# A change to a kernel

A Trainium2 kernel in raw Bass. Each change is traced through the code before it is run; then its result is given, and at the end why.

## The inputs

From the reference program:

~~~python
D_MODEL = 2048
BATCH = 1
SEQ = 256
DEPTH = 1
MIX_WIDTH = D_MODEL
DIFF_WIDTH = MIX_WIDTH // 2
MLA_WIDTH = MIX_WIDTH - DIFF_WIDTH
DIFF_HEAD_DIM = 64
DIFF_V_DIM = 2 * DIFF_HEAD_DIM
DIFF_HEADS = DIFF_WIDTH // DIFF_V_DIM
DIFF_ROT_DIM = DIFF_HEAD_DIM // 4
ROPE_THETA = 500000.0
LAMBDA_INIT_STD = 0.1
MLA_V_DIM = 128
MLA_HEADS = MLA_WIDTH // MLA_V_DIM
MLA_NOPE_DIM = 128
MLA_ROPE_DIM = 64
MLA_ROPE_THETA = 10000.0
Q_LORA_RANK = D_MODEL // 4
KV_LORA_RANK = D_MODEL // 8
D_FF = 4 * D_MODEL
Q_BLOCK = 128
NORM_EPS = 1e-6
N_MOD = 6
DIFF_Q_COLS = DIFF_HEADS * 2 * DIFF_HEAD_DIM
DIFF_K_COLS = DIFF_HEADS * 2 * DIFF_HEAD_DIM
DIFF_V_COLS = DIFF_HEADS * DIFF_V_DIM
IN_COLS = DIFF_Q_COLS + DIFF_K_COLS + DIFF_V_COLS + Q_LORA_RANK + KV_LORA_RANK + MLA_ROPE_DIM
FOX_HEADS = 8
FOX_HEAD_DIM = 128
FOX_WIDTH = FOX_HEADS * FOX_HEAD_DIM
NSA_HEADS = 8
NSA_KV_GROUPS = 2
NSA_HPG = NSA_HEADS // NSA_KV_GROUPS
NSA_QK_DIM = 192
NSA_V_DIM = 128
CMP_BLOCK = 32
def setup_inputs(seed=0):
    out = dict(first_inputs(seed))
    for name, value in second_inputs(seed + 1).items():
        if name != "x":
            out[name + "_2"] = value
    return out
def setup_inputs(seed=0):
    import zlib
    import numpy as np
    out = dict(_drawn_inputs(seed))
    spreads = {}
    factors = {'g_norm_mix': 8.0,
     'lambda_q1': 200.0,
     'lambda_k1': 64.0,
     'lambda_q2': 8.0,
     'lambda_k2': 8.0,
     'g_diff_sub': 6.597,
     'g_q_a': 8.0,
     'g_kv_a': 8.0,
     'g_norm_ffn': 3.283,
     'norm_attn_2': 5.527,
     'fox_f_bias_2': 64.0,
     'fox_q_gain_2': 8.0,
     'fox_k_gain_2': 8.0,
     'nsa_q_gain_2': 8.0,
     'nsa_kc_gain_2': 8.0,
     'nsa_ks_gain_2': 8.0,
     'nsa_kw_gain_2': 8.0,
     'cmp_pe_k_2': 8.0,
     'cmp_pe_v_2': 42.794,
     'norm_ffn_2': 4.033}
    for name, (base, spread) in spreads.items():
        noise = np.random.default_rng([zlib.crc32(name.encode()), seed]).standard_normal(out[name].shape)
        drawn = base * np.exp(spread * noise) if base else spread * noise
        out[name] = __import__('jax').numpy.asarray(drawn.astype(out[name].dtype))
    for name, factor in factors.items():
        out[name] = (out[name] * factor).astype(out[name].dtype)
    return out
~~~

## The kernel

This version passes the check below. Parts that the changes do not touch are left out, as marked.

~~~python
from contextlib import ExitStack
import numpy as np
import concourse.bass as bass
from concourse import mybir
F32 = mybir.dt.float32
F32R = mybir.dt.float32r
I32 = mybir.dt.int32
U8 = mybir.dt.uint8
ACT = mybir.ActivationFunctionType
ALU = mybir.AluOpType
AX = mybir.AxisListType.X
P = 128
D = 2048
KD = D // P
T = 256
NT = T // P
CW = 512
# ... lines 18 to 20 left out
HEADS = 8
DIFF_W = 1024
Q_LORA, KV_LORA, ROPE_M, ROPE_D = 512, 256, 64, 16
IN1 = 3 * DIFF_W + Q_LORA + KV_LORA + ROPE_M
# ... lines 25 to 30 left out
HALF1 = FF1 // 2
FOX_W = 1024
# ... lines 33 to 37 left out
GB0 = GA0 + D
GROUPS, HPG = 2, 4
CMP, STRIDE, NB, HID = 32, 16, 15, 256
ROWS = GROUPS * NB
FOX_SCALE = 128.0 ** -0.5
# ... lines 43 to 48 stand in the diff
PI_IN = 3.1415925
class At:
    def __init__(self, k, m=0, i=0):
        self.k, self.m, self.i = k, m, i
    def __add__(self, d):
        return At(self.k + d, self.m, self.i)
    def times(self, f, base=0):
        return At(self.k * f + base, self.m * f, self.i)
    def slot(self, ring):
        assert self.m % ring == 0
        return self.k % ring
    def round(self, ring):
        return At(self.k // ring, self.m // ring, self.i)
    def val(self, d=0):
        return self.i * self.m + (self.k + d) if self.m else self.k + d
    def known(self):
        return self.m == 0
# ... lines 66 to 89 left out
def build(nc, A, out):
    ctx = ExitStack()
    with ctx:
        sems = {}
        def S(name):
            if name not in sems:
                sems[name] = ctx.enter_context(nc.semaphore(name))
            return sems[name]
        def sb(name, shape, dt=F32):
            return ctx.enter_context(nc.sbuf_tensor(name, shape, dt))
        ident = sb("ident", [P, P])
        upper = sb("upper", [P, P])
        ones = sb("ones", [P, P])
        vecA = sb("vecA", [P, P])
        vecB = sb("vecB", [P, 72])
        modT = sb("modT", [P, 96])
# ... lines 106 to 123 left out
        h_hi = sb("h_hi", [P, KD, T], F32R)
        h_lo = sb("h_lo", [P, KD, T], F32R)
        used = []
        def place(name, shape, dt, kib):
            size = int(np.prod(shape[1:])) * 4
            with ExitStack() as s:
                if kib:
                    s.enter_context(nc.sbuf_tensor(name + "_under", [P, int(kib * 1024)], U8))
# ... lines 132 to 138 stand in the diff
        pos_i = place("pos_i", [P, NT], I32, 17)
        pos_f = place("pos_f", [P, NT], F32, 17.125)
# ... lines 141 to 149 left out
        proj = place("proj", [P, NT, IN1], F32, 28)
# ... lines 151 to 153 left out
        dqT = place("dqT", [P, HEADS, T], F32, 59)
        dkT = place("dkT", [P, HEADS, T], F32, 67)
        o_tok = place("o_tok", [P, NT, DIFF_W], F32, 28)
        osq = place("osq", [P, NT, DIFF_W], F32, 75)
# ... lines 158 to 173 stand in the diff
        gtmp = [place(f"gtmp{b}", [P, CW], F32, 68 + 2 * b) for b in range(2)]
        gfin = [place(f"gfin{c}", [P, CW], F32, kib) for c, kib in enumerate((64, 66, 72, 82))]
# ... lines 176 to 222 left out
        acc = [ctx.enter_context(nc.psum_tensor(f"acc{b}", [P, NT, CW], F32)) for b in range(2)]
        tp = [ctx.enter_context(nc.psum_tensor(f"tp{b}", [P, CW], F32)) for b in range(2)]
# ... lines 225 to 242 left out
        for nk in ([KD] * 8 + [4] * 3 + [2] * 4 + [KD] * 4 + ([KD] * 8 + [32] * 4) * 2 + [KD] * 7 + [KD] * 7
                   + [KD] * 3 + [KD, 8, KD, 8] * 4 + [KD] * 4
                   + [KD] * (2 * GRP2[0]) + [4 * GRP2[0]] * 4 + [KD] * (2 * GRP2[1]) + [4 * GRP2[1]] * 4):
# ... lines 246 to 263 left out
        tp_full = [S(f"tp_full{b}") for b in range(2)]
        tp_free = [S(f"tp_free{b}") for b in range(2)]
# ... lines 266 to 278 left out
        def load_chunk(ring, w, row0, col, width, nk, h, L, between=None):
# ... lines 280 to 303 left out
        def act_halves(act, nk, width, h, L, after=None, macs=0):
# ... lines 305 to 310 left out
        def dve_halves(dve, nk, width, h, L, after=None, macs=0, mac=None):
            nh = -(-nk // 2)
# ... lines 313 to 320 left out
        def pe_halves(pe, nk, width, h, a, st_hi, st_lo, before=None, after=None):
# ... lines 322 to 338 left out
        def pe_transposes(pe, use, blocks):
            b, r = use.slot(2), use.round(2)
            if not r.known() or r.k:
                pe.wait_ge(tp_free[b], r.val())
# ... lines 343 to 345 left out
            last.then_inc(tp_full[b], 1)
        def uses_before(upto, b):
            return (upto + 1 - b) // 2
        def tp_wait(eng, use):
            eng.wait_ge(tp_full[use.slot(2)], use.round(2).val(1))
            return tp[use.slot(2)], tp_free[use.slot(2)]
        block = ctx.enter_context(nc.Block())
        @block.sync
        def _(sp):
            n = Counts()
            ring = Ring(sp)
# ... lines 357 to 363 stand in the diff
                nonlocal macs_so_far
# ... lines 365 to 368 left out
            def weights(w, chunks, nk, row0=0, col0=0, uniform=None, widths={}, macs=0):
                nonlocal macs_so_far
                nh, nl = -(-nk // 2), -(-nk // 4) + macs
                where = mac_after(nk, macs)
                def chunk(c):
                    def between(q, L):
                        if q in where:
                            ada(c.times(macs, macs_so_far) + where.index(q), L)
                            return True
                    load_chunk(ring, w, row0, c.times(CW, col0).val(), widths.get(c.k, CW) if c.known() else CW, nk,
                               c.times(nh, n.half), c.times(nl, n.load), between)
                chunk_loop(sp, chunks, chunks if uniform is None else uniform, chunk,
                           lambda i: ring.enter(i, {lo_done.name: 2 * nh, mac_done.name: 2 * macs}), ring.leave)
# ... lines 382 to 396 stand in the diff
            assert macs_so_far == 6 * KD
            w2 = A["w_in_2"][0]
            weights(w2, 7, KD, uniform=6, widths={6: HEADS})
            weights(w2, 7, KD, col0=NSA0, uniform=6, widths={6: NSA_W - 6 * CW})
            w1k = A["cmp_w1_k_2"][0].rearrange("(l d) h -> d l h", d=QH)
            w1v = A["cmp_w1_v_2"][0].rearrange("(l d) h -> d l h", d=P)
# ... lines 403 to 443 left out
        def _(pool):
# ... lines 445 to 463 left out
            for lo, width, base in ((0, P, 0), (P, T, P)):
                for tile, fill in ((dist, NEG), (cmask, -NEG)):
                    last = nc.gpsimd.affine_select(out=tile[:, lo:lo + width], in_=tile[:, lo:lo + width],
                                                   pattern=[[-1, width]], compare_op=ALU.is_ge, fill=fill, base=base,
# ... lines 468 to 473 stand in the diff
            link(nc.gpsimd.memset(maskc[:], 1.0))
# ... lines 475 to 478 left out
            pool.sem_inc(S("cmp_masks"), 1)
        @block.scalar
        def _(act):
            n = Counts()
            link = Chain(act, S("act_order"))
            act.dma_start(rowsA[0:96, :], A["b_ada"][0].rearrange("(r c) -> r c", c=P)).then_inc(S("rowsA_loaded"), 16)
            act.dma_start(rowsA[96:112, :], A["c"][0].rearrange("(r c) -> r c", c=P)).then_inc(S("rowsA_loaded"), 16)
            act.dma_start(rowsA[112:128, :], A["g_norm_mix"][0].rearrange("(r c) -> r c", c=P)).then_inc(
# ... lines 487 to 489 left out
            for t, vec in enumerate(("lambda_q1", "lambda_k1", "lambda_q2", "lambda_k2")):
                act.dma_start(lams[:, t, :], A[vec].partition_broadcast(P).rearrange("p a b -> p (a b)")).then_inc(
# ... lines 492 to 531 left out
            def scaled(tag, chunks):
                for c in chunks:
                    cols = slice(c * CW, (c + 1) * CW)
# ... lines 535 to 572 left out
            def weights(chunks, nk, drain, uniform=None, widths={}, first=None, late=None, macs=0, leave_last=False,
                        during={}):
                nh, nl = -(-nk // 2), -(-nk // 4) + macs
                def chunk(c):
                    def after(j):
                        if c.known() and c.k == 0:
                            if first:
                                first(j)
                        elif j == min(1, nh - 1):
                            drain(c + -1)
                        elif j == 3 and late:
                            late(c + -1)
                        if c.known() and c.k in during:
                            during[c.k](j)
                    act_halves(act, nk, widths.get(c.k, CW) if c.known() else CW, c.times(nh, n.half),
                               c.times(nl, n.load), after, macs)
                chunk_loop(act, chunks, chunks if uniform is None else uniform, chunk)
                if not leave_last:
                    drain(At(chunks - 1))
                    if late:
                        late(At(chunks - 1))
                n.half += nh * chunks
                n.load += nl * chunks
                n.acc += chunks
            def copy_out(dst, nk, widths={}, rstd=None):
                nh, half0, acc0 = -(-nk // 2), n.half, n.acc
# ... lines 599 to 626 left out
            nc.scalar.activation(lsq[:], proj[:, :, LAT0:LAT0 + Q_LORA + KV_LORA], ACT.Square).then_inc(
# ... lines 628 to 630 left out
            for p in range(3):
                bank, free = tp_wait(act, At(use + p))
                if p >= 2:
                    act.wait_ge(S("lat_ready"), p - 1)
                for kk in range(2):
                    k = 2 * p + kk
                    g = gain("g_q_a", k) if k < 4 else gain("g_kv_a", k - 4)
                    last = nc.scalar.activation(pd[1][:, p % 2, kk, :], bank[:, kk * T:(kk + 1) * T], ACT.Copy, scale=g)
                last.then_inc(free, 1)
            use += 3
            for u in range(8):
                if (use + u) % 2 == 0:
                    bank, free = tp_wait(act, At(use + u))
# ... lines 644 to 650 stand in the diff
                    for c in range(2):
                        for t in range(NT):
# ... lines 653 to 656 left out
                if i >= 1:
                    h = i - 1
                    bank, free = tp_wait(act, At(use + h))
                    if h >= 2:
                        act.wait_ge(S("diff_pv"), h - 1)
                    nc.scalar.activation(pdT[h % 2][:].rearrange("p a b -> p (a b)"), bank[:], ACT.Copy).then_inc(free, 1)
# ... lines 663 to 673 left out
            for u in range(4):
                bank, free = tp_wait(act, At(use + u))
# ... lines 676 to 680 left out
            for u in range(12):
                if (use + u) % 2 == 0:
                    bank, free = tp_wait(act, At(use + u))
                    g = u // 4
                    dst, parts, scale = ((qnT, P, MLA_SCALE), (qrT, 64, MLA_SCALE), (knT, P, 1.0))[g]
                    nc.scalar.activation(dst[0:parts, 2 * (u % 4):2 * (u % 4) + 2, :].rearrange("p a b -> p (a b)"),
# ... lines 687 to 692 stand in the diff
                    for t in range(NT):
                        k = 2 * i + t
# ... lines 695 to 700 stand in the diff
                    if h >= 2:
                        act.wait_ge(S("mla_pv"), h - 1)
                    nc.scalar.activation(pmT[h % 2][:].rearrange("p a b -> p (a b)"), bank[:], ACT.Copy).then_inc(free, 1)
# ... lines 704 to 718 stand in the diff
                if 1 <= j < 5:
                    o1_piece(j + 3)
            def squares_of_x1(c):
# ... lines 722 to 728 stand in the diff
                if not (c.known() and c.k == 0):
                    tp_wait(act, c.times(2, ff_use - 1))
                a = c + ff_acc
                nc.scalar.activation(relu[:], acc[a.slot(2)][:], ACT.Relu).then_inc(acc_free[a.slot(2)], 2)
            def f_hi_out(c):
                for b in range(2):
                    bank, _ = tp_wait(act, c.times(2, ff_use + b))
                    nc.scalar.activation(f_hi[:, bass.ds(c.times(4).val(2 * b), 2), :],
                                         bank[:].rearrange("p (a b) -> p a b", a=2), ACT.Copy).then_inc(
                                             S("f_hi_done"), 1)
            for part in range(2):
                ff_use, ff_half, ff_acc = use + 8 * (part == 0), n.half, n.acc
                weights(8, KD, relu_drain, late=f_hi_out, macs=0 if part else 2, leave_last=True, first=first_chunk(
# ... lines 742 to 748 stand in the diff
                    elif j == 3:
                        f_hi_out(At(7))
                    elif j == 4 and part == 1:
# ... lines 752 to 759 stand in the diff
                def mix2_squares(c):
# ... lines 761 to 763 left out
                def during_next(c):
# ... lines 765 to 770 left out
                            mix2_piece(2 * c + (j - 10) // 2)
# ... lines 772 to 777 stand in the diff
                elif j == 3:
# ... lines 779 to 791 left out
            def fox_turned(u):
                bank, free = tp_wait(act, At(fox_use + u))
# ... lines 794 to 796 left out
            def square_part(j):
                if 2 <= j < 6:
# ... lines 799 to 801 left out
                    t, cols = j % 2, slice((j - 2) // 2 * FOX_W, ((j - 2) // 2 + 1) * FOX_W)
# ... lines 803 to 1060 left out
        def _(dve):
# ... lines 1062 to 1066 left out
            def scaled(tag, chunks):
                for c in chunks:
                    cols = slice(c * CW, (c + 1) * CW)
                    V.tensor_scalar(xs[:, 1, cols], x[:, 1, cols], stat[:, 7:8], None, ALU.mult).then_inc(
                        S(tag + "_xs1"), 1)
            def norm(tag):
                dve.wait_ge(S(tag + "_sumsq"), 4)
                token_sums(stat[:, 0:2], 0)
                V.tensor_scalar(stat[:, 2:4], stat[:, 0:2], 1.0 / D, EPS, ALU.mult, ALU.add).then_inc(S(tag + "_var"), 1)
                dve.wait_ge(S(tag + "_std"), 1)
                link(V.reciprocal(stat[:, 6:8], stat[:, 4:6]))
                dve.sem_inc(S(tag + "_rstd"), 1)
                scaled(tag, range(2))
            bank, free = tp_wait(dve, At(0))
            V.tensor_copy(vecA[:], bank[:, 0:P]).then_inc(free, 1)
            dve.wait_ge(free, 1)
            dve.sem_inc(S("vec_made"), 1)
            dve.wait_ge(S("c_sigmoid"), 1)
# ... lines 1085 to 1096 stand in the diff
                    V.scalar_tensor_tensor(a[:], w, c_k, a[:], ALU.mult, ALU.add).then_inc(S("mac_done"), 1)
            def one_mac():
                nonlocal macs_so_far
# ... lines 1100 to 1105 left out
            def mod_column(g, use):
                bank, free = tp_wait(dve, At(use))
                link(V.tensor_tensor(modT[:, g * KD:(g + 1) * KD], bank[:, 0:KD], vecA[:, g * KD:(g + 1) * KD], ALU.add))
                dve.sem_inc(free, 1)
            def norm_scale(k, m, g):
                link(V.scalar_tensor_tensor(gmod[:, k * KD:(k + 1) * KD], modT[:, m:m + KD], 1.0, g, ALU.add, ALU.mult))
                dve.sem_inc(S("mod_made"), 1)
# ... lines 1113 to 1183 left out
            def weights(chunks, nk, drain, uniform=None, widths={}, first=None, late=None, macs=0, leave_last=False,
                        during={}):
                nonlocal macs_so_far
                nh, nl = -(-nk // 2), -(-nk // 4) + macs
                def chunk(c):
                    def after(j):
                        if c.known() and c.k == 0:
                            if first:
                                first(j)
                        elif j == min(1, nh - 1):
                            drain(c + -1)
                        elif j == 3 and late:
                            late(c + -1)
                        if c.known() and c.k in during:
                            during[c.k](j)
                    dve_halves(dve, nk, widths.get(c.k, CW) if c.known() else CW, c.times(nh, n.half),
                               c.times(nl, n.load), after, macs, lambda o, L: mac(c.times(macs, macs_so_far) + o, L))
                chunk_loop(dve, chunks, chunks if uniform is None else uniform, chunk)
                if not leave_last:
                    drain(At(chunks - 1))
                    if late:
                        late(At(chunks - 1))
                n.half += nh * chunks
                n.load += nl * chunks
                n.acc += chunks
                macs_so_far += macs * chunks
            def copy_out(dst, nk, widths={}, rstd=None):
                nh, half0, acc0 = -(-nk // 2), n.half, n.acc
# ... lines 1212 to 1247 left out
            def rope_early(j):
# ... lines 1249 to 1252 left out
                if j in (3, 5):
                    lo = 0 if j == 3 else DIFF_W
                    rope(proj[:, :, lo:lo + DIFF_W].rearrange("p t (h d) -> p t h d", d=64), ROPE_D // 2, cosd, sind, 16, rt)
            w7 = {7: IN1 - 7 * CW}
            use = 4
            weights(8, KD, copy_out(proj, KD, w7), uniform=6, widths=w7, macs=2, during={6: rope_early},
# ... lines 1259 to 1265 stand in the diff
                link(V.tensor_reduce(stat[:, 2 * k:2 * k + 2], lsq[:, :, lo:lo + width], AX, ALU.add))
                link(V.tensor_scalar(stat[:, 2 * k:2 * k + 2], stat[:, 2 * k:2 * k + 2], 1.0 / width, EPS,
                                     ALU.mult, ALU.add))
            dve.sem_inc(S("lat_var"), 1)
            kr = proj[:, :, IN1 - ROPE_M:IN1].rearrange("p t (h d) -> p t h d", h=1)
# ... lines 1271 to 1277 left out
            dve.sem_inc(S("lat_normed"), 1)
            for p in range(3):
                u = At(use + p)
                dve.wait_ge(tp_free[u.slot(2)], u.round(2).val(1))
                split_sbuf(pd[1][:, p % 2], c_hi[:, 2 * p:2 * p + 2, :], c_lo[:, 2 * p:2 * p + 2, :], S("lat_ready"))
            use += 3
            for u in range(8):
                if (use + u) % 2 == 1:
                    bank, free = tp_wait(dve, At(use + u))
                    dst, scale = (dqT, DIFF_SCALE) if u < 4 else (dkT, 1.0)
# ... lines 1288 to 1296 stand in the diff
                    dve.wait_ge(S("diff_exp"), i)
# ... lines 1298 to 1327 left out
            def o_variance(j):
                link(V.tensor_scalar(rcp[:, 0:16], rcp[:, 0:16], 1.0 / P, EPS, ALU.mult, ALU.add))
                dve.sem_inc(S("o_var"), 1)
# ... lines 1331 to 1336 left out
                                ALU.mult).then_inc(S("o_normed"), 1)
# ... lines 1338 to 1348 stand in the diff
                    dst, parts, scale = ((qnT, P, MLA_SCALE), (qrT, 64, MLA_SCALE), (knT, P, 1.0))[u // 4]
# ... lines 1350 to 1352 left out
            o1_piece = split_piece(oT, h_hi, h_lo, "o1")
            for i in range(HEADS + 2):
# ... lines 1355 to 1370 left out
                if i >= 2:
# ... lines 1372 to 1388 stand in the diff
                        gate_there(use)
                    dve.wait_ge(half_used, c.times(nh, half0).val(nh))
# ... lines 1391 to 1397 stand in the diff
                        last = V.tensor_tensor(x[:, t, cols], x[:, t, cols], gtmp[t][:], ALU.add)
                    last.then_inc(ready, 1)
                return drain
# ... lines 1401 to 1410 stand in the diff
            ffc = 0
            def square_drain(c):
                a = c + ff_acc
                dve.wait_ge(acc_free[a.slot(2)], a.round(2).times(2).val(2))
                V.tensor_tensor(relu[:], relu[:], relu[:], ALU.mult).then_inc(S("relu_squared"), 1)
            def f_lo_out(c):
                r = c + ffc
                for b in range(2):
                    dve.wait_ge(S("f_hi_done"), r.times(2).val(b + 1))
                    cols, u = bass.ds(c.times(4).val(2 * b), 2), c.times(2, ff_use + b)
                    V.tensor_tensor(f_lo[:, cols, :], tp[u.slot(2)][:].rearrange("p (a b) -> p a b", a=2),
                                    f_hi[:, cols, :].bitcast(F32), ALU.subtract).then_inc(tp_free[u.slot(2)], 1)
            for part in range(2):
                ff_use, ff_acc = use + 8 * (part == 0), n.acc
                during_ff1 = (first_chunk(lambda: norm("ff"), modulated("ff", use), lambda: scaled("ff", range(2, 4))) if part == 0 else
                              lambda j: x_drain(At(3)) if j == 1 else None)
                weights(8, KD, square_drain, late=f_lo_out, macs=0 if part else 2, leave_last=True, first=during_ff1)
                use = ff_use + 16
                def during_ff2(j):
                    if j == 1:
# ... lines 1431 to 1443 stand in the diff
                    cols = slice(c * CW, (c + 1) * CW)
                    for t in range(NT):
                        last = V.tensor_tensor(x[:, t, cols], x[:, t, cols], gfin[c][:], ALU.mult)
# ... lines 1447 to 1455 left out
                weights(4, HALF1 // P, x_drain, first=during_ff2, leave_last=True, uniform=0,
# ... lines 1457 to 1485 left out
            def finish_x3(j):
                if 2 <= j < 6:
                    t, cols = j % 2, slice((j - 2) // 2 * (D // 2), ((j - 2) // 2 + 1) * (D // 2))
# ... lines 1489 to 1497 left out
            def head_sums(j):
                if 4 <= j < 8:
                    dve.wait_ge(S("fox_squares"), j - 3)
                    t, part = j % 2, (j - 4) // 2
# ... lines 1502 to 1504 left out
            def during_v(j):
# ... lines 1506 to 1511 left out
                if 2 <= j < 6:
                    t, part = j % 2, (j - 2) // 2
# ... lines 1514 to 1814 left out
            for g, size in enumerate(GRP2):
# ... lines 1816 to 1864 left out
                x_drain = add_to_x(4 * size, S("y_ready") if last_group else None)
# ... lines 1866 to 1868 left out
        def _(pe):
            n = Counts()
            MM, TR = nc.tensor.matmul, pe_transposes
# ... lines 1872 to 1877 left out
            def ada_sum(g, use):
                a, u = acc_ada[g], At(use)
                b = u.slot(2)
                pe.wait_ge(tp_free[b], u.round(2).val())
                pe.wait_ge(S("mac_done"), (g + 1) * KD)
                for k in range(KD):
                    last = MM(tp[b][:, k:k + 1], a[:, k * P:(k + 1) * P], ones[:, 0:1], start=True, stop=True)
                last.then_inc(tp_full[b], 1)
# ... lines 1886 to 1904 left out
            def prepared(tag):
                return (lambda j: pe.wait_ge(S(tag + "_ready"), j + 1)), None
# ... lines 1907 to 1918 left out
            def weights(chunks, nk, st_hi, st_lo, uniform=None, widths={}, first=(None, None), late=None, during={}):
                nh = -(-nk // 2)
                def chunk(c):
                    is_first = c.known() and c.k == 0
                    def after(j):
                        if is_first:
                            if first[1]:
                                first[1](j)
                        elif j == 1 and late:
                            late(c + -1)
                        if c.known() and c.k in during:
                            during[c.k](j)
                    before = first[0] if is_first else None
                    pe_halves(pe, nk, widths.get(c.k, CW) if c.known() else CW, c.times(nh, n.half), c + n.acc,
                              st_hi, st_lo, before, after)
                chunk_loop(pe, chunks, chunks if uniform is None else uniform, chunk)
                n.half += nh * chunks
                n.acc += chunks
# ... lines 1937 to 1942 left out
            for p in range(3):
                TR(pe, At(use + p), grid(proj, LAT0 + 2 * p * P))
            use += 3
# ... lines 1946 to 1953 stand in the diff
                if i < HEADS:
# ... lines 1955 to 1966 left out
                if i >= 2:
                    h = i - 2
                    u = At(use + h)
                    pe.wait_ge(tp_free[u.slot(2)], u.round(2).val(1))
# ... lines 1971 to 1980 left out
            pe.wait_ge(S("o_normed"), NT)
# ... lines 1982 to 1989 stand in the diff
                step = (QH, QH, T)[u // 4]
# ... lines 1991 to 2001 stand in the diff
                        pe.wait_ge(S("mla_exp"), i - 1)
                    for t in range(NT):
                        dst = acc[i % 2][:, 0, t * T:(t + 1) * T]
# ... lines 2005 to 2010 stand in the diff
                    TR(pe, At(use + h), grid(pm[h % 2], 0))
                if i >= 2:
                    h = i - 2
                    u = At(use + h)
                    pe.wait_ge(tp_free[u.slot(2)], u.round(2).val(1))
                    if h >= 2:
                        pe.wait_ge(S("mla_o"), h - 1)
                    for kk in range(2):
                        last = MM(sc[h % 2][:, 0:T], kv_tok[:, kk, h * T + P:(h + 1) * T], pmT[h % 2][:, kk, :],
# ... lines 2020 to 2040 stand in the diff
            def turn_relu(c):
                r = c + ffc
                pe.wait_ge(S("relu_squared"), r.val(1))
                for b in range(2):
                    TR(pe, c.times(2, ff_use + b), grid(relu, 2 * b * P))
            def wait_hidden(upto):
                for b in range(2):
                    pe.wait_ge(tp_free[b], uses_before(upto, b))
            for part in range(2):
                ff_use = use + 8 if part == 0 else use
                weights(8, KD, h_hi, h_lo, late=turn_relu, first=modulated("ff", use) if part == 0 else (None, None))
                use = ff_use + 16
                all_split = use
                def before(j):
                    if j in (0, HALF1 // P // 2 - 2):
                        wait_hidden(all_split - (2 if j == 0 else 0))
# ... lines 2057 to 2068 stand in the diff
                weights(4, HALF1 // P, f_hi, f_lo, uniform=0, first=(before, during_ff2),
                        during={c + 1: turn_gained(c) for c in range(3)} if part else {})
# ... lines 2071 to 2308 left out
~~~

## The check

Each version is built for the chip and then run in the instruction-level simulator with its race detector on. The run must end, and the outputs must be finite and agree with the reference within bounds. A version can fail by a data race, a semaphore race, a deadlock, NaN or inf, wrong values, a read of memory that it has not written, or a refusal by the build. The simulator fills memory that was never written with NaN and refuses most reads of bytes that still belong to an earlier tile. The race detector takes semaphore waits and drains, with what follows from them, as order. Queue order serves between TensorE's matmuls and transposes, except in the row-tile case below; on another engine it does not order a compute instruction's write after an earlier compute instruction's read, whatever the distance. It also counts as data races, when nothing orders them, two engines on one PSUM bank and 32-partition quadrant, reads included; two matmuls from different row tiles of one tiling mode into one bank and quadrant; and two Pool instructions in which different Q7 cores both read or both write the same 16 partitions, the cores being counted from each operand's start partition. A wait on an engine's compute instruction covers its earlier compute instructions. Most reads of SBUF or PSUM bytes last written under another tensor's name are refused, padding included.

## Change 1, to the kernel above

~~~diff
--- before.py
+++ after.py
@@ -43,6 +43,8 @@
 NSA_SCALE = 192.0 ** -0.5
 SLOPES = [float(2.0 ** (-8.0 * (h + 1) / HEADS)) for h in range(HEADS)]
 GRP2 = (6, 5)
+ADA_ORDER = (0, 1, 3, 2, 4, 5)
+GATE_M, GATE_F = 3, 5
 CAUSAL = P + T
 ROUND = 12582912.0
 PI2 = (6.28125, float(np.float32(0.0019350051879882812)), float(np.float32(2 * np.pi - 6.28125 - 0.0019350051879882812)))
@@ -132,7 +134,7 @@
                 t = s.enter_context(nc.sbuf_tensor(name, shape, dt))
             used.append((kib + size / 1024, name))
             return t
-        acc_ada = [place(f"acc_ada{g}", [P, D], F32, kib) for g, kib in enumerate((0, 8, 0, 8, 44, 75))]
+        acc_ada = [place(f"acc_ada{g}", [P, D], F32, kib) for g, kib in enumerate((0, 8, 0, 8, 44, 74))]
         lams = place("lams", [P, 4, 64], F32, 40)
         rowsA = place("rowsA", [P, P], F32, 16)
         rowsB = place("rowsB", [96, P], F32, 16.5)
@@ -158,16 +160,15 @@
         pd = [place(f"pd{b}", [P, 2, NT, T], F32, 75 + 4 * b) for b in range(2)]
         pdT = [place(f"pdT{b}", [P, 2, T], F32, (40, 55.25)[b]) for b in range(2)]
         q_tok = place("q_tok", [P, NT, 1536], F32, 44)
-        kv_tok = place("kv_tok", [P, NT, D], F32, 59)
+        kv_tok = place("kv_tok", [P, NT, D], F32, 60)
         qnT = place("qnT", [P, HEADS, T], F32, 28)
         knT = place("knT", [P, HEADS, T], F32, 36)
-        qrT = place("qrT", [64, HEADS, T], F32, 75)
-        krT = place("krT", [64, T], F32, 83)
+        qrT = place("qrT", [64, HEADS, T], F32, 76)
+        krT = place("krT", [64, T], F32, 24)
         pm = [place(f"pm{b}", [P, NT, T], F32, 16 + 2 * b) for b in range(2)]
         pmT = [place(f"pmT{b}", [P, 2, T], F32, 20 + 2 * b) for b in range(2)]
-        rt2 = place("rt2", [P, 4, NT * 8 * 32], F32, 75)
-        gate_b = place("gate_b", [P, D], F32, 74)
-        dgt = place("dgt", [P, 4, P], F32, 72)
+        rt2 = place("rt2", [P, 4, NT * 8 * 32], F32, 76)
+        gate_m = place("gate_m", [P, D], F32, 52)
         f_hi = place("f_hi", [P, HALF1 // P, T], F32R, 0)
         f_lo = place("f_lo", [P, HALF1 // P, T], F32R, 32)
         relu = place("relu", [P, NT, CW], F32, 64)
@@ -357,7 +358,7 @@
             mac_done = S("mac_done")
             macs_so_far = 0
             def ada(m, L):
-                group, k = m.k // KD, At(m.k % KD, m.m, m.i)
+                group, k = ADA_ORDER[m.k // KD], At(m.k % KD, m.m, m.i)
                 src = A["w_ada"][0][bass.ds(k.times(P).val(), P), group * D:(group + 1) * D]
                 ring(L, raw[:, L.slot(RING)].rearrange("p a b -> p (a b)"), src, mac_done, m + 1)
             def ada_loads(count):
@@ -382,15 +383,23 @@
                 n.half += nh * chunks
                 n.load += nl * chunks
                 macs_so_far += macs * chunks
+            def gate_bias(position, nth):
+                group = ADA_ORDER[position]
+                sp.wait_ge(S("gate_zero"), nth)
+                sp.dma_start(acc_ada[position][0:1, :],
+                             A["b_ada"][0][group * D:(group + 1) * D].rearrange("(r c) -> r c", r=1)).then_inc(
+                                 S("gate_bias"), 16)
             ada_loads(RING)
             sp.dma_start(x[:], A["x"][0].rearrange("(t p) d -> p t d", p=P)).then_inc(S("x_loaded"), 16)
             ada_loads(2 * KD - RING)
             weights(A["w_in"][0], 8, KD, uniform=6, widths={7: IN1 - 7 * CW}, macs=2)
+            gate_bias(GATE_M, 1)
             ada_loads(HEADS + 1)
             weights(A["w_q_b"][0], 3, 4, uniform=0, macs=1)
             weights(A["w_kv_b"][0], 4, 2, uniform=0, macs=1)
             ada_loads(HEADS)
             weights(A["w_out"][0], 4, KD, macs=2)
+            gate_bias(GATE_F, 2)
             for part in range(2):
                 weights(A["w_ff1"][0], 8, KD, col0=part * HALF1, macs=0 if part else 2)
                 weights(A["w_ff2"][0], 4, HALF1 // P, row0=part * HALF1)
@@ -468,6 +477,10 @@
                                                    channel_multiplier=1)
                     link(last)
             pool.sem_inc(S("masks_made"), 1)
+            pool.wait_ge(S("mod_made"), 1)
+            nc.gpsimd.memset(acc_ada[GATE_M][:], 0.0).then_inc(S("gate_zero"), 1)
+            pool.wait_ge(S("mla_pv"), HEADS)
+            nc.gpsimd.memset(acc_ada[GATE_F][:], 0.0).then_inc(S("gate_zero"), 1)
             pool.wait_ge(S("cmp_in"), 1)
             link(nc.gpsimd.iota(distc[:], pattern=[[P, NT], [-STRIDE, NB]], base=1 - CMP, channel_multiplier=1,
                                 allow_small_or_imprecise_dtypes=True))
@@ -644,7 +657,7 @@
                     dst, scale = (dqT, DIFF_SCALE) if u < 4 else (dkT, 1.0)
                     nc.scalar.activation(dst[:, 2 * (u % 4):2 * (u % 4) + 2, :].rearrange("p a b -> p (a b)"),
                                          bank[:], ACT.Copy, scale=scale).then_inc(free, 1)
-            use += 8 + 1
+            use += 8
             for i in range(HEADS + 1):
                 if i < HEADS:
                     act.wait_ge(S("diff_max"), i + 1)
@@ -687,6 +700,9 @@
                                          bank[0:parts, :], ACT.Copy, scale=scale).then_inc(free, 1)
             use += 12
             o1_piece = split_piece(oT, h_hi, "o1")
+            def gate_rows(gate, q):
+                bank, free = tp_wait(act, At(use + q))
+                nc.scalar.activation(gate[:, q * CW:(q + 1) * CW], bank[:], ACT.Copy).then_inc(free, 1)
             for i in range(HEADS + 1):
                 if i < HEADS:
                     act.wait_ge(S("mla_max"), i + 1)
@@ -695,6 +711,11 @@
                         last = nc.scalar.activation(pm[i % 2][:, t, :], acc[i % 2][:, 0, t * T:(t + 1) * T], ACT.Exp,
                                                     bias=mxs[:, 32 + k:33 + k], accum_out=sums[:, 32 + k:33 + k])
                     last.then_inc(S("mla_exp"), 1)
+                if i < 2:
+                    for q in (2 * i, 2 * i + 1):
+                        gate_rows(gate_m, q)
+                    if i == 1:
+                        use += 4
                 if i >= 1:
                     h = i - 1
                     bank, free = tp_wait(act, At(use + h))
@@ -704,15 +725,6 @@
                     if h < 4:
                         o1_piece(h)
             use += HEADS
-            def gate_rows():
-                nonlocal use
-                for q in range(4):
-                    bank, free = tp_wait(act, At(use + q))
-                    nc.scalar.activation(gate_b[:, q * CW:(q + 1) * CW], bank[:], ACT.Copy).then_inc(free, 1)
-                use += 4
-            def at_last(j, nh, do):
-                if j == nh - 1:
-                    do()
             def split(j):
                 if j == 1:
                     act.wait_ge(S("mla_o"), HEADS)
@@ -722,7 +734,7 @@
                 act.wait_ge(S("x1_ready"), c.k + 1)
                 chunk_squares("ff", c.k)
             weights(4, KD, lambda c: None, late=squares_of_x1, uniform=0, macs=2,
-                    first=lambda j: (split(j), at_last(j, KD // 2, gate_rows)))
+                    first=split)
             use += 1
             def relu_drain(c):
                 act.wait_ge(half_used, c.times(8, ff_half).val(8))
@@ -742,7 +754,7 @@
                     lambda: (act.wait_ge(S("mod_made"), 2), norm("ff")),
                     modulated("ff", use, gmod[:, KD:2 * KD], modT[:, 3 * KD:4 * KD]),
                     lambda: scaled("ff", range(2, 4))) if part == 0 else None)
-                use = ff_use + 16 + (part == 0)
+                use = ff_use + 16
                 def during_ff2(j):
                     if j == 1:
                         relu_drain(At(7))
@@ -752,8 +764,8 @@
                         for c in range(4):
                             act.dma_start(gfin[c][:], A["g_final"][c * CW:(c + 1) * CW].partition_broadcast(P)).then_inc(
                                 S("gfin_loaded"), 16)
-                    elif j == HALF1 // P // 2 - 1 and part == 0:
-                        gate_rows()
+                    elif 6 <= j < 10 and part == 0:
+                        gate_rows(acc_ada[GATE_F], j - 6)
                 def final_squares(c):
                     act.wait_ge(S("x2_ready"), 5 + c)
                     chunk_squares("fin", c)
@@ -772,6 +784,8 @@
                     return after
                 weights(4, HALF1 // P, lambda c: None, first=during_ff2, uniform=0,
                         during={c + 1: during_next(c) for c in range(3)} if part else {})
+                if part == 0:
+                    use += 4
             def first_fox(j):
                 if j == 2:
                     final_squares(3)
@@ -1085,12 +1099,14 @@
             link(V.tensor_tensor(cT[:], stat[:, 0:16], vecA[:, 96:112], ALU.mult))
             macs_so_far = 0
             def mac(m, L):
-                group, k = m.k // KD, At(m.k % KD, m.m, m.i)
-                a = acc_ada[group]
+                position, k = m.k // KD, At(m.k % KD, m.m, m.i)
+                a = acc_ada[position]
                 dve.wait_ge(raw_loaded[L.slot(RING)], L.round(RING).times(16).val(16))
                 w = raw[:, L.slot(RING)].rearrange("p a b -> p (a b)")
                 c_k = cT[:, bass.ds(k.val(), 1)]
-                if k.known() and k.k == 0:
+                if k.known() and k.k == 0 and position in (GATE_M, GATE_F):
+                    dve.wait_ge(S("gate_bias"), 16 if position == GATE_M else 32)
+                if k.known() and k.k == 0 and position not in (GATE_M, GATE_F):
                     V.tensor_scalar(a[:], w, c_k, None, ALU.mult).then_inc(S("mac_done"), 1)
                 else:
                     dve.wait_ge(S("mac_done"), m.val())
@@ -1259,7 +1275,7 @@
                     first=first_chunk(lambda: None, modulated("mix", use)))
             all_drained("proj_made")
             use += 8
-            mod_column(2, use)
+            mod_column(3, use)
             use += 1
             dve.wait_ge(S("lat_squares"), 1)
             for k, (lo, width) in enumerate(((0, Q_LORA), (Q_LORA, KV_LORA))):
@@ -1288,9 +1304,6 @@
                     V.tensor_scalar(dst[:, 2 * (u % 4):2 * (u % 4) + 2, :].rearrange("p a b -> p (a b)"),
                                     bank[:], scale, None, ALU.mult).then_inc(free, 1)
             use += 8
-            bank, free = tp_wait(dve, At(use))
-            V.tensor_copy(krT[:], bank[0:64, 0:T]).then_inc(free, 1)
-            use += 1
             for i in range(HEADS + 2):
                 if 1 <= i <= HEADS:
                     h = i - 1
@@ -1338,11 +1351,12 @@
             weights(3, 4, copy_out(q_tok, 4), uniform=0, macs=1, during={2: o_sums})
             weights(4, 2, copy_out(kv_tok, 2), uniform=0, macs=1, first=o_variance,
                     during={c: lambda j, c=c: o_scaled(c - 2) for c in (2, 3)})
-            mod_column(3, use)
-            use += 1
             all_drained("mla_drained")
             rope(q_tok[:].rearrange("p t (h d) -> p t h d", d=QH)[:, :, :, P:QH], ROPE_M // 2, cosm, sinm, HEADS, rt2)
             dve.sem_inc(S("mla_made"), 1)
+            bank, free = tp_wait(dve, At(use))
+            V.tensor_copy(krT[:], bank[0:64, 0:T]).then_inc(free, 1)
+            use += 1
             for u in range(12):
                 if (use + u) % 2 == 1:
                     bank, free = tp_wait(dve, At(use + u))
@@ -1372,17 +1386,11 @@
                     h = i - 2
                     dve.wait_ge(S("mla_pv"), h + 1)
                     V.tensor_copy(oT[:, HEADS + h, :], sc[h % 2][:, 0:T]).then_inc(S("mla_o"), 1)
-            use += HEADS
-            def gate_diagonals(group, tag, ks):
-                for k in ks:
-                    if k >= 4:
-                        dve.wait_ge(S(tag + "_spread"), k - 3)
-                    V.tensor_scalar(dgt[:, k % 4, :], ident[:], modT[:, group * KD + k:group * KD + k + 1], None,
-                                    ALU.mult).then_inc(S(tag + "_diag"), 1)
+            use += 4 + HEADS
             def gate_there(upto):
                 for b in range(2):
                     dve.wait_ge(tp_free[b], uses_before(upto, b))
-            def add_gated(nk, ready):
+            def add_gated(nk, ready, gate):
                 nh, half0, acc0 = nk // 2, n.half, n.acc
                 def drain(c):
                     if c.known() and c.k == 0:
@@ -1391,7 +1399,7 @@
                     a = c + acc0
                     cols = bass.ds(c.times(CW).val(), CW)
                     for t in range(NT):
-                        V.tensor_tensor(gtmp[t][:], acc[a.slot(2)][:, t, :], gate_b[:, cols], ALU.mult).then_inc(
+                        V.tensor_tensor(gtmp[t][:], acc[a.slot(2)][:, t, :], gate[:, cols], ALU.mult).then_inc(
                             acc_free[a.slot(2)], 1)
                     dve.wait_ge(acc_free[a.slot(2)], a.round(2).times(2).val(2))
                     for t in range(NT):
@@ -1401,10 +1409,7 @@
             def split(j):
                 if 1 <= j < 5:
                     o1_piece(j + 3)
-            gate_m_parts = {j: range(2 * j - 2, KD if j == 7 else 2 * j) for j in range(1, 8)}
-            use += 4
-            weights(4, KD, add_gated(KD, S("x1_ready")), macs=2,
-                    first=lambda j: (split(j), gate_diagonals(2, "gate_m", gate_m_parts.get(j, ()))))
+            weights(4, KD, add_gated(KD, S("x1_ready"), gate_m), macs=2, first=split)
             mod_column(4, use)
             use += 1
             norm_scale(1, 4 * KD, vecB[:, 0:KD])
@@ -1431,13 +1436,9 @@
                         square_drain(At(7))
                     elif j == 3:
                         f_lo_out(At(7))
-                    elif j == 4 and part == 0:
-                        mod_column(5, ff_use + 16)
-                    elif j >= 8 and part == 0:
-                        gate_diagonals(5, "gate_f", (2 * j - 16, 2 * j - 15))
                 if part == 0:
-                    use += 5
-                x_drain = add_gated(HALF1 // P, S("x2_ready"))
+                    use += 4
+                x_drain = add_gated(HALF1 // P, S("x2_ready"), acc_ada[GATE_F])
                 def gained(c):
                     dve.wait_ge(S("gfin_loaded"), 64)
                     dve.wait_ge(S("fin_sumsq"), c + 1)
@@ -1946,8 +1947,6 @@
             for u in range(8):
                 TR(pe, At(use + u), grid(proj, 2 * u * P))
             use += 8
-            TR(pe, At(use), [((slice(0, 64), slice(t * P, (t + 1) * P)), proj[:, t, IN1 - ROPE_M:IN1]) for t in range(NT)])
-            use += 1
             for b in range(2):
                 pe.wait_ge(tp_free[b], uses_before(use, b))
             for i in range(HEADS + 2):
@@ -1982,8 +1981,6 @@
             for u in range(4):
                 TR(pe, At(use + u), grid(o_tok, 2 * u * P))
             use += 4
-            ada_sum(3, use)
-            use += 1
             pe.wait_ge(S("mla_made"), 1)
             def head_pair(u):
                 src, base, width = ((q_tok, 0, P), (q_tok, P, 64), (kv_tok, 0, P))[u // 4]
@@ -1991,11 +1988,20 @@
                 return [((slice(0, width), slice(kk * T + t * P, kk * T + (t + 1) * P)),
                          src[:, t, (2 * (u % 4) + kk) * step + base:(2 * (u % 4) + kk) * step + base + width])
                         for kk in range(2) for t in range(NT)]
+            TR(pe, At(use), [((slice(0, 64), slice(t * P, (t + 1) * P)), proj[:, t, IN1 - ROPE_M:IN1]) for t in range(NT)])
+            use += 1
             for u in range(12):
                 TR(pe, At(use + u), head_pair(u))
             use += 12
             for b in range(2):
                 pe.wait_ge(tp_free[b], uses_before(use, b))
+            def gate_sum(position, use, q):
+                u = At(use + q)
+                pe.wait_ge(tp_free[u.slot(2)], u.round(2).val())
+                if q == 0:
+                    pe.wait_ge(S("mac_done"), (position + 1) * KD)
+                MM(tp[u.slot(2)][:], ones[:], acc_ada[position][:, q * CW:(q + 1) * CW], start=True, stop=True).then_inc(
+                    tp_full[u.slot(2)], 1)
             for i in range(HEADS + 2):
                 if i < HEADS:
                     if i >= 2:
@@ -2005,6 +2011,11 @@
                         MM(dst, qnT[:, i, t * P:(t + 1) * P], knT[:, i, :], start=True, stop=False)
                         last = MM(dst, qrT[:, i, t * P:(t + 1) * P], krT[:], start=False, stop=True)
                     last.then_inc(S("mla_scores"), 1)
+                if i < 2:
+                    for q in (2 * i, 2 * i + 1):
+                        gate_sum(GATE_M, use, q)
+                    if i == 1:
+                        use += 4
                 if 1 <= i <= HEADS:
                     h = i - 1
                     pe.wait_ge(S("mla_probs"), i)
@@ -2020,21 +2031,7 @@
                                   start=kk == 0, stop=kk == 1)
                     last.then_inc(S("mla_pv"), 1)
             use += HEADS
-            def gate_spread(tag, ks, use):
-                for k in ks:
-                    u = At(use + k // 4)
-                    if k % 4 == 0:
-                        pe.wait_ge(tp_free[u.slot(2)], u.round(2).val())
-                    pe.wait_ge(S(tag + "_diag"), k + 1)
-                    MM(tp[u.slot(2)][:, k % 4 * P:(k % 4 + 1) * P], ones[:], dgt[:, k % 4, :], start=True,
-                       stop=True).then_inc(S(tag + "_spread"), 1)
-                    if k % 4 == 3:
-                        pe.wait_ge(S(tag + "_spread"), k + 1)
-                        pe.sem_inc(tp_full[u.slot(2)], 1)
-            gate_use = use
-            weights(4, KD, h_hi, h_lo, first=(prepared("o1")[0],
-                                              lambda j: gate_spread("gate_m", (2 * j, 2 * j + 1), gate_use)))
-            use += 4
+            weights(4, KD, h_hi, h_lo, first=prepared("o1"))
             ada_sum(4, use)
             use += 1
             ffc = 0
@@ -2057,12 +2054,10 @@
                 def during_ff2(j):
                     if j == 1:
                         turn_relu(At(7))
-                    elif j == 4 and part == 0:
-                        ada_sum(5, all_split)
-                    elif j >= 8 and part == 0:
-                        gate_spread("gate_f", (2 * j - 16, 2 * j - 15), all_split + 1)
+                    elif 4 <= j < 8 and part == 0:
+                        gate_sum(GATE_F, all_split, j - 4)
                 if part == 0:
-                    use += 5
+                    use += 4
                 def turn_gained(c):
                     return lambda j: (turn_x("x_gained", all_split, 2 * c + (j - 8) // 2)
                                       if j in (8, 10) else None)
~~~

### Trace

1. The diff, in order.
- Constants: ADA_ORDER, GATE_M = 3, GATE_F = 5.
- Placements (KiB): acc_ada[5] 75→74, kv_tok 59→60, qrT and rt2 75→76, krT 83→24. gate_b (74) and dgt (72) go; gate_m at 52 is new.
- SP: `ada` maps position to group; `gate_bias` DMAs bias row 0 of acc_ada[3] and acc_ada[5].
- Pool: two memsets, semaphore gate_zero.
- ACT: one bank use fewer before diff attention; gate_rows moves into MLA trips 0–1 and into ff2 j = 6..9.
- DVE: the gate groups' first mac accumulates; mod_column(3) replaces mod_column(2); krT's copy moves after mla_made; diagonals go; add_gated takes a gate.
- PE: kr transpose moves, ada_sum(3) and ada_sum(5) go, gate_sum replaces gate_spread.

2. Order of the macs. SP counts 32 for positions 0–1, 8*2 = 16 for position 2, 9+3+4 = 16 for position 3, 8+4*2 = 16 for position 4, 8*2 = 16 for position 5. Position 2 now carries group 3, and the column read after w_in is `mod_column(3, use)`, adding vecA columns 48..63. Position 3 carries group 2, the attention gate. Positions 4 and 5 are unchanged. modT for groups 2 and 5 is no longer made; its printed readers were the removed diagonals.

3. Is the arithmetic right? The memset zeroes [128, 2048], the DMA puts b_ada in row 0, and macs add w*c per partition. `MM(tp..., ones[:], acc_ada[position][:, q*CW...])` sums 128 partitions into every output row, giving bias plus sum, broadcast. Output is [128, 512] fp32, one full 2 KiB bank, within the Trainium skill's PSUM limit. Values hold.

4. First mac of a gate position. m = 48: k is known and 0, so DVE waits gate_bias 16, skips the tensor_scalar, waits mac_done 48, and accumulates. m = 80 waits gate_bias 32. The old initial write needed the same `k.known() and k.k == 0`. If chunk 0 of ff1 were not peeled, `first` callbacks keyed on a known chunk 0 would never run either, so it is peeled.

5. Is the memset of acc_ada[3] (8..16) ordered after acc_ada[1], the same bytes? norm_scale's linked op precedes `mod_made`, and its scale column came from PE's sum of acc_ada[1] through tp_full. Pool waits mod_made 1, so PE's reads and DVE's writes are covered. Pool's write is earlier than the old first mac; tenants of 8..16 in the left-out placements cannot be seen. The printed ones are only acc_ada[1] and acc_ada[3].

6. The semaphores. SP waits gate_zero 1, sends the DMA, +16; waits 2, sends, +16. Could the second DMA mix with the wait for 16? It needs gate_zero 2, which needs mla_pv 8, which follows PE's wait on mac_done 64, which follows DVE's wait on 16. Full multiples are waited, as the Trainium skill's DMA page asks.

7. Deadlock? SP stops before the ff1 loads until MLA's pv ends. MLA needs w_q_b, w_kv_b, position 3 and the first eight loads of position 4, all issued earlier. Pool's later cmp masks come behind mla_pv, which does not depend on them. No cycle.

8. acc_ada[5], 74..82. Of the printed tenants it overlaps dkT (67..75), kv_tok (60..76), qrT and rt2 (76..84), pd (75..83), osq (75..83). Later neighbours: relu 64..68, gtmp 68..72, gfin 72..74 and 82..84. None touches it.

9. kv_tok now reaches 75..76, bytes of osq and pd[0]. That KiB is t = 1, columns 1792..2047, chunk 3 only. o_sums runs in w_q_b chunk 2, and o_variance's linked o_var precedes the drain of chunk 3. pd's PE reads lie before the latent projections. The left-out copy_out lines cannot be checked, but the dependence on o_var/o_normed makes the order plausible.

10. Are proj's kr bytes still proj's when the late transpose reads them? Each row is 3904*4 = 15616 bytes. kr for t = 0 sits at 28+15 = 43..43.25; for t = 1 at 58.25..58.5. o_tok is 28..36, pdT[0] 40..42, pdT[1] 55.25..57.25, q_tok 44..56, dqT from 59, kv_tok from 60. None hits. knT (36..44) and gate_m (52..60) do, but they are written after waits on later PE uses. This closes on the numbers.

11. krT at 24..25: pmT ends at 24, proj starts at 28. DVE writes it after tp_full, which follows PE's wait on mla_made; PE's scores come after its tp_free wait for all prior uses. f_hi covers it only later.

12. gate_m (52..60) overlaps q_tok 52..56. ACT writes after tp_full of gate_sum, behind all twelve transposes on PE. DVE reads after `gate_there(use)`, evaluated at call with 4+HEADS included. f_lo later overwrites gate_m; the drain's acc_free wait covers those reads.

13. Bank use counts. Diff onwards drops by one for kr on all three. After o's four, kr replaces ada_sum(3), so ACT's hidden increment remains five. MLA: PE i = 0 q0,q1; i = 1 scores, q2,q3, use+4, then probs 0. ACT does exp0, q0,q1, exp1, q2,q3, use+4, probs 0. DVE adds 12. PE's q2 waits only for ACT's q0, which needs score 1: no cycle.

14. ff2 part 0: all_split..+3 on PE at j = 4..7, ACT at 6..9 with `use` = ff_use+16 until after weights, DVE +4. turn_relu(7) at j = 1 used the two before. ACT overwrites slice q of acc_ada[5] only after PE's tp_full for it; the first drain waits tp_free through gate_there. wait_hidden(all_split) at j = 14 asks for counts already passed. The net change after both parts is two fewer uses, so later parity stands.

15. Forecast. No printed line yields a fault. The riskiest new access is the late read of proj's kr columns, closed by the 43 and 58.25 KiB offsets lying outside every printed tenant; the residual risk is a left-out tenant of 8..16 or 24..25. A pass is expected.

Verdict before the run: it passes the check (chance of passing: 75 in 100).

### Result

The version passed the check. It also gave the right result on a Trainium2 chip.

## Why change 1 passed

A near version read memory that it had not written, or went out of bounds:

~~~text
RuntimeError: Attempt to read data for sbuf tensor dqT (id: 80) accessed memory that's potentially conflicting with
  - krT (line 134, 
~~~

From that version to this one:

~~~diff
--- before.py
+++ after.py
@@ -165,5 +165,5 @@
         knT = place("knT", [P, HEADS, T], F32, 36)
         qrT = place("qrT", [64, HEADS, T], F32, 76)
-        krT = place("krT", [64, T], F32, 58.5)
+        krT = place("krT", [64, T], F32, 24)
         pm = [place(f"pm{b}", [P, NT, T], F32, 16 + 2 * b) for b in range(2)]
         pmT = [place(f"pmT{b}", [P, 2, T], F32, 20 + 2 * b) for b in range(2)]
@@ -658,5 +658,5 @@
                     nc.scalar.activation(dst[:, 2 * (u % 4):2 * (u % 4) + 2, :].rearrange("p a b -> p (a b)"),
                                          bank[:], ACT.Copy, scale=scale).then_inc(free, 1)
-            use += 8 + 1
+            use += 8
             for i in range(HEADS + 1):
                 if i < HEADS:
@@ -1305,7 +1305,4 @@
                                     bank[:], scale, None, ALU.mult).then_inc(free, 1)
             use += 8
-            bank, free = tp_wait(dve, At(use))
-            V.tensor_copy(krT[:], bank[0:64, 0:T]).then_inc(free, 1)
-            use += 1
             for i in range(HEADS + 2):
                 if 1 <= i <= HEADS:
@@ -1358,4 +1355,7 @@
             rope(q_tok[:].rearrange("p t (h d) -> p t h d", d=QH)[:, :, :, P:QH], ROPE_M // 2, cosm, sinm, HEADS, rt2)
             dve.sem_inc(S("mla_made"), 1)
+            bank, free = tp_wait(dve, At(use))
+            V.tensor_copy(krT[:], bank[0:64, 0:T]).then_inc(free, 1)
+            use += 1
             for u in range(12):
                 if (use + u) % 2 == 1:
@@ -1948,6 +1948,4 @@
                 TR(pe, At(use + u), grid(proj, 2 * u * P))
             use += 8
-            TR(pe, At(use), [((slice(0, 64), slice(t * P, (t + 1) * P)), proj[:, t, IN1 - ROPE_M:IN1]) for t in range(NT)])
-            use += 1
             for b in range(2):
                 pe.wait_ge(tp_free[b], uses_before(use, b))
@@ -1991,4 +1989,6 @@
                          src[:, t, (2 * (u % 4) + kk) * step + base:(2 * (u % 4) + kk) * step + base + width])
                         for kk in range(2) for t in range(NT)]
+            TR(pe, At(use), [((slice(0, 64), slice(t * P, (t + 1) * P)), proj[:, t, IN1 - ROPE_M:IN1]) for t in range(NT)])
+            use += 1
             for u in range(12):
                 TR(pe, At(use + u), head_pair(u))
~~~

krT could not stay at 83 KiB, because the moved qrT and rt2 now fill 76..84. The passing version has `krT = place("krT", [64, T], F32, 24)`, which is 1 KiB at 24..25. pmT[1] ends at 24 and proj starts at 28. Its copy now stands after `dve.sem_inc(S("mla_made"), 1)`, behind diff attention.

The near version put krT at 58.5..59.5 and copied it right after the dqT and dkT transposes. dqT starts at 59, so the copy took the first 512 bytes of its rows in partitions 0 to 63, before the score matmuls read them. The message names that pair: a read of dqT meeting krT. The deciding rule comes from the check: most reads of bytes last written under another tensor's name are refused. On a chip the scores would likely be wrong (not run).

Moving the copy requires proj's kr columns to survive until the later transpose. They lie at 43..43.25 and 58.25..58.5, clear of o_tok, both pdT, q_tok, dqT and kv_tok. knT and gate_m do cover them, but each is written only after a `tp_wait` on a PE use issued later than the kr transpose. Tenants of 24..25 in the left-out lines cannot be checked from the print.

The trace in hindsight. Steps 10 and 11 decided it: they place proj's kr columns and krT's new bytes, and order the late writers.

Step 5 is false in "The printed ones are only acc_ada[1] and acc_ada[3]": f_hi, 32*256*4 = 32 KiB at 0..32, also covers 8..16. It is written later, in ff1, behind a `tp_wait` on PE uses issued after `gate_sum` read acc_ada[3], so the order holds.

Step 15 is false: "lying outside every printed tenant". knT (36..44), gate_m (52..60) and f_lo (32..64) contain those offsets; step 10 had named the first two with the waits that order them.

Steps 4, 9 and 13 lean on left-out lines (`chunk_loop`, `copy_out`, ACT's hidden `use`). The run settles these for the checker, with the doubts over hidden tenants of 8..16 and 24..25.

To carry over. When a change moves a small tile and the time of its copy, add up its bytes against every tensor still to be read at that time, and check that the copy's source bytes survive until the new place.
